# Four-layer mixed network: attention, feed-forward, expert routing, gated recurrence and windowed attention

A Trainium2 kernel in raw Bass, and a series of changes to it. Each change is traced through the code, then its result is given.

The kernel keeps 256 tokens of width 1024 in `X`, with a transposed copy in `XT`, and runs two post-norm layers and then two pre-norm layers. TensorE multiplies high and low `float32r` halves of weights and activations, VectorE and ScalarE evacuate PSUM pairs handed out by `pair` and returned by `freed`, and weights pass through a ring filled by DMA. Temporary tiles come from one `arena` through `take`, and resetting `Area.at` reuses its bytes. Instructions are emitted with tokens of the instructions they must wait for, and generators placed in `lanes` are advanced by `pump()` between weight loads. In `window`, eight units of four heads rotate through three slots of `Ls`, `Ds` and `PTs`, and `mt` collects the token of each unit's write to `XT`.

## The inputs

The reference program's inputs, by name, type and shape:

~~~text
x: float32 [1, 256, 1024]
rel_bias: float32 [32, 4]
w_in: float32 [2, 1024, 2240]
mla_q_norm: float32 [2, 384]
mla_kv_norm: float32 [2, 256]
mla_w_uq: float32 [2, 384, 768]
mla_w_uk: float32 [2, 256, 512]
mla_w_uv: float32 [2, 256, 512]
diff_lambda: float32 [2, 4, 64]
diff_norm: float32 [2, 128]
w_o: float32 [2, 1024, 1024]
ln1_g: float32 [2, 1024]
ln1_b: float32 [2, 1024]
ln2_g: float32 [2, 1024]
ln2_b: float32 [2, 1024]
ffn_w_gate: float32 [1, 1024, 2816]
ffn_w_up: float32 [1, 1024, 2816]
ffn_w_down: float32 [1, 2816, 1024]
moe_router: float32 [1, 1024, 8]
moe_w_gate: float32 [1, 8, 1024, 3584]
moe_w_up: float32 [1, 8, 1024, 3584]
moe_w_down: float32 [1, 8, 3584, 1024]
p_2: float32 [2, 1, 256, 256]
positions_2: int32 [1, 256]
norm_mix_2: float32 [2, 1024]
norm_ffn_2: float32 [2, 1024]
norm_ple_2: float32 [2, 1024]
hy_w_in_2: float32 [1, 1024, 3080]
hy_b_in_2: float32 [1, 3080]
rg_conv_w_2: float32 [1, 4, 512]
rg_conv_b_2: float32 [1, 512]
rg_w_a_2: float32 [1, 8, 64, 64]
rg_b_a_2: float32 [1, 512]
rg_w_x_2: float32 [1, 8, 64, 64]
rg_b_x_2: float32 [1, 512]
rg_lambda_2: float32 [1, 512]
ml_conv_w_2: float32 [1, 4, 1024]
ml_conv_b_2: float32 [1, 1024]
ml_norm_2: float32 [1, 512]
hy_w_out_2: float32 [1, 1024, 1024]
at_w_qkv_2: float32 [1, 1024, 1536]
at_q_norm_2: float32 [1, 64]
at_k_norm_2: float32 [1, 64]
at_sinks_2: float32 [1, 16]
at_w_out_2: float32 [1, 1024, 1024]
ff_w_up_2: float32 [2, 1024, 6144]
ff_conv_w_2: float32 [2, 3, 3072]
ff_conv_b_2: float32 [2, 3072]
ff_w_down_2: float32 [2, 3072, 1024]
ple_w_gate_2: float32 [2, 1024, 1024]
ple_w_proj_2: float32 [2, 256, 1024]
~~~

## The kernel

This version passes the check below. Parts that the changes do not touch are left out, as marked.

~~~python
import math
from contextlib import ExitStack
import numpy as np
import concourse.bass as bass
from concourse import mybir
ALU = mybir.AluOpType
ACT = mybir.ActivationFunctionType
F = mybir.dt.float32
I32 = mybir.dt.int32
FR = mybir.dt.float32r
AX = mybir.AxisListType.X
P = 128
STOP = 99
CAP = 128
NS = 3
NU = 6
NX = 3
AREA = 14336
NEG = -1e30
ALPHA = 4 ** 0.25
HEAD = [0, 2, 1, 3]
GELU_C = math.sqrt(2.0 / math.pi)
CONSTS = [("ident", 128), ("ones", 256), ("tri", 128), ("iota", 256), ("bd2", 2), ("rot", 128), ("anti", 128), ("fold", 128),
          ("maskM", 256), ("maskW", 256), ("cos1", 256), ("oh", 384), ("sel4", 512), ("tri8", 64), ("invf", 1)]
SMALLS = [("qn0", 3), ("qn1", 3), ("kvn0", 2), ("kvn1", 2), ("dn0", 1), ("dn1", 1),
          ("g10", 8), ("g11", 8), ("b10", 8), ("b11", 8), ("g20", 8), ("g21", 8), ("b20", 8), ("b21", 8),
          ("router", 64), ("nm0", 8), ("nm1", 8), ("nf0", 8), ("nf1", 8), ("np0", 8), ("np1", 8),
          ("bin", 24), ("bif", 2), ("wif", 64), ("rcw", 16), ("rcb", 4), ("rwa", 256), ("rwx", 256), ("rba", 4), ("rbx", 4),
# ... lines 29 to 36 left out
def const_array():
# ... lines 38 to 48 left out
    put("iota", np.tile(np.arange(256), (P, 1)))
# ... lines 50 to 79 left out
    put("tri8", np.tile((np.arange(8)[None, :] < np.arange(8)[:, None]).reshape(1, 64), (P, 1)))
# ... lines 81 to 83 left out
class Prog:
# ... lines 85 to 91 left out
    def sem(self, name):
        s = self.ctx.enter_context(self.nc.semaphore(name))
# ... lines 94 to 176 left out
def program(nc, ctx, pr, d, out, plan, listed):
    def sb(name, shape, dt=F):
        return ctx.enter_context(nc.sbuf_tensor(name, shape, dt))
    V, A, G, T = nc.vector, nc.scalar, nc.gpsimd, nc.tensor
    def v(fn, args, *after, **kw):
        return pr.op("V", fn, args, after, kw)
    def a(fn, args, *after, **kw):
        return pr.op("A", fn, args, after, kw)
    def g(fn, args, *after, **kw):
        return pr.op("G", fn, args, after, kw)
    def mm(o, lhsT, rhs, start, stop, *after, inc=False, **kw):
        kw = dict(kw, start=start, stop=stop)
        return pr.op("T", T.matmul, (o, lhsT, rhs), after, kw, inc=inc)
    def act(o, i, func, *after, **kw):
        return pr.op("A", A.activation, (o, i, func), after, kw)
    def tt(o, x, y, op, *after):
        return v(V.tensor_tensor, (o, x, y, op), *after)
    def ts(o, x, s1, s2, op0, op1, *after):
        if op1 is None:
            return v(V.tensor_scalar, (o, x, s1, None, op0), *after)
        return v(V.tensor_scalar, (o, x, s1, s2, op0, op1), *after)
    def stt(o, x, s, y, op0, op1, *after):
        return v(V.scalar_tensor_tensor, (o, x, s, y, op0, op1), *after)
# ... lines 200 to 203 left out
    MUL, ADD, SUB, MAX, MIN = ALU.mult, ALU.add, ALU.subtract, ALU.max, ALU.min
    coff, cn = offsets(CONSTS)
    soff, sn = offsets(SMALLS)
    CT = sb("consts", [P, cn])
    SM = sb("smalls", [P, sn])
    X = sb("X", [P, 2, 1024])
    XT = sb("XT", [P, 8, 256])
    LG = sb("LG", [P, 2, 1024])
    RAW = sb("raw", [P, NS, 2048])
    WH = sb("wh", [P, NU, 1024], FR)
    WL = sb("wl", [P, NU, 1024], FR)
    XH = sb("xh", [P, 8, 256], FR)
    XL = sb("xl", [P, 8, 256], FR)
    YH = sb("yh", [P, 5, 256], FR)
    YL = sb("yl", [P, 5, 256], FR)
    Tz = sb("Tz", [P, 4, 256])
    CS = sb("CS", [P, 2, 256])
    SC = sb("SC", [P, 1024])
    AR = sb("arena", [P, AREA])
    PSM = ctx.enter_context(nc.psum_tensor("psum", [P, 8, 512], F))
    def C(name):
        o, n = coff[name]
        return CT[:, o:o + n]
    def S(name):
        o, n = soff[name]
        return SM[:, o:o + n]
# ... lines 230 to 232 left out
    def take(*shape):
        n = int(np.prod(shape))
        o = Area.at
        Area.at += n
        assert Area.at <= AREA, Area.at
        w = AR[:, o:o + n]
        if len(shape) == 2:
            return w.rearrange("p (a b) -> p a b", a=shape[0])
        if len(shape) == 3:
            return w.rearrange("p (a b c) -> p a b c", a=shape[0], b=shape[1])
        return w
    free = [[] for _ in range(8)]
    turn = [0]
    held = set()
    def pair(fixed=None, hold=False):
        while fixed is None and turn[0] % 4 in held:
            turn[0] += 1
        i = turn[0] % 4 if fixed is None else fixed
        if fixed is None:
            turn[0] += 1
        if hold:
            held.add(i)
        return i, PSM[:, 2 * i:2 * i + 2, :].rearrange("p a b -> p (a b)"), free[2 * i] + free[2 * i + 1]
    def freed(i, *tokens):
        held.discard(i)
        free[2 * i] = list(tokens)
        free[2 * i + 1] = list(tokens)
# ... lines 260 to 313 left out
    def ahead():
        while (ring["out"] < NU and ring["fetched"] < len(plan) and plan[ring["fetched"]] is not None
               and (ring["half"] is not None or not ring["busy"][ring["m"] % len(ring["raws"])])):
            fetch()
    def load(src, shape, by="cols"):
        listed.append((src, shape, by))
        if plan is None:
# ... lines 321 to 335 left out
    def fewer_raws():
        q = ring["m"] % len(ring["raws"])
        assert ring["half"] is None or q < NS
        ring["m"] = q if q < NS else 0
        assert not any(ring["busy"][NS:])
        del ring["raws"][NS:], ring["raw"][NS:], ring["busy"][NS:]
# ... lines 342 to 348 left out
    def release(s, *tokens):
        if plan is None:
            return
        if isinstance(s, tuple):
            ring["raw"][s[1]] = list(tokens)
            ring["busy"][s[1]] = False
            return
        ring["free"][s] = list(tokens)
        ring["out"] -= 1
# ... lines 358 to 365 left out
    def load_ln(gn, bn, after):
        pr.dma("A", s_ln, LG[:, 0, :], d[gn].partition_broadcast(P), after)
        return pr.dma("A", s_ln, LG[:, 1, :], d[bn].partition_broadcast(P), after)
    def rsqrt(dst, val, w, *after):
        x1, hv = w
        t = ts(x1.bitcast(I32), val.bitcast(I32), 1, None, ALU.logical_shift_right, None, *after)
# ... lines 372 to 377 left out
        return t
    def log1p_neg_exp(dst, x, w, *after):
        e, s, q = w
        t = ts(s, x, -1.0, None, MUL, None, *after)
# ... lines 382 to 391 left out
        return tt(dst, dst, s, MUL, t)
    def row_scales(groups, inv_n, eps, heads, *after, at=256):
        w = len(groups) * heads
        i, ps, fr = pair()
        last = None
        for t in range(2):
            for n, chunks in enumerate(groups):
                for c, sq in enumerate(chunks):
                    o = ps[:, t * w + n * heads:t * w + (n + 1) * heads]
                    last = mm(o, sq[:, t * P:(t + 1) * P], C("bd2") if heads == 2 else ones[:, 0:1], c == 0,
                              c == len(chunks) - 1, fr, *after, inc=(t == 1 and n == len(groups) - 1 and c == len(chunks) - 1))
        val, r, w1, w2 = (SC[:, o:o + 2 * w] for o in (at, at + 2 * w, at + 4 * w, at + 6 * w))
        tk = None
        if isinstance(inv_n, list):
            pv = ps[:, 0:2 * w].rearrange("p (t n) -> p t n", t=2)
            vv = val.rearrange("p (t n) -> p t n", t=2)
            for n, (x, y) in enumerate(zip(inv_n, eps)):
                tk = ts(vv[:, :, n], pv[:, :, n], x, y, MUL, ADD, last)
        else:
            tk = ts(val, ps[:, 0:2 * w], inv_n, eps, MUL, ADD, last)
        freed(i, tk)
        tk = rsqrt(r, val, (w1, w2), tk)
        return r.rearrange("p (t n) -> p t n", t=2), tk
# ... lines 415 to 423 left out
    def gemm_a(ps, w, c0, x, kn, *after, inc=True):
        tk = None
        for k in range(kn):
            wh, wl = w[0][:, k, c0:c0 + P], w[1][:, k, c0:c0 + P]
            mm(ps, wh, x[0][:, k, :], k == 0, False, *after, XW[k] if x is XX else None)
            mm(ps, wh, x[1][:, k, :], False, False)
            tk = mm(ps, wl, x[0][:, k, :], False, k == kn - 1, inc=inc and k == kn - 1)
        return tk
    def step_b(ps, x, w, first, last, *after, inc=False):
        mm(ps, x[0], w[0], first, False, *after)
        mm(ps, x[0], w[1], False, False)
# ... lines 435 to 460 left out
    XX, YY = (XH, XL), (YH, YL)
    XW = [[] for _ in range(8)]
    def splits(src, k0, n, *after):
        o = []
        for k in range(k0, k0 + n, 2):
            th, tl = split(XH[:, k:k + 2, :], XL[:, k:k + 2, :], src[:, k:k + 2, :], after)
            XW[k] = XW[k + 1] = [th, tl]
            o += [th, tl]
        return o
    def to_xT(Z, tz, scale, bias, *after):
        outs = []
        for b in range(2):
# ... lines 473 to 481 left out
            for k in (0, 2, 1, 3):
                kk = 4 * b + k
                o, s = XT[:, kk, :], ps[:, k * 256:(k + 1) * 256]
                sc = scale[:, kk:kk + 1]
                if k < 2:
                    bb = {} if bias is None else {"bias": bias[:, kk:kk + 1]}
                    x = act(o, s, ACT.Identity if bias is not None else ACT.Copy, tk, *after, scale=sc, **bb)
                elif bias is None:
                    x = ts(o, s, sc, None, MUL, None, tk, *after)
                else:
                    x = ts(o, s, sc, bias[:, kk:kk + 1], MUL, ADD, tk, *after)
                tks.append(x)
            freed(i, *tks)
            outs += splits(XT, 4 * b, 2, tks[0], tks[2]) + splits(XT, 4 * b + 2, 2, tks[1], tks[3])
        return outs
    def layer_norm(banks, tb, gb, gT, bT, base, free_src):
        st = SC[:, 0:24].rearrange("p (t h s) -> p t h s", t=2, h=2)
        mv = SC[:, 24:28].rearrange("p (t s) -> p t s", t=2)
        rs, w1, w2, nb, va = (SC[:, o:o + 2] for o in (28, 30, 32, 34, 36))
        Z = take(2, 1024)
        tags, bt = [], []
        for t in range(2):
            for h in range(2):
                z = Z[:, t, h * 512:(h + 1) * 512]
                if banks is not None:
                    x = stt(z, X[:, t, h * 512:(h + 1) * 512], ALPHA, banks(t, h), MUL, ADD, tb(t, h))
                    tags.append(x)
                else:
                    z = base[:, t, h * 512:(h + 1) * 512]
                    x = tb(t, h)
                bt.append(v(V.bn_stats, (st[:, t, h, :], z), x))
        if banks is not None:
            free_src(tags)
        else:
            Z = base
        for t in range(2):
            x = v(V.bn_aggr, (mv[:, t, :], st[:, t, :, :]), *bt)
            x = ts(va[:, t:t + 1], mv[:, t, 1:2], 1e-5, None, ADD, None, x)
        x = rsqrt(rs, va, (w1, w2), x)
        x0 = v(V.scalar_tensor_tensor, (nb[:, 1:2], mv[:, 1, 0:1], -1.0, rs[:, 1:2], MUL, MUL), x)
        z1 = act(Z[:, 1, :], Z[:, 1, :], ACT.Identity, x0, scale=rs[:, 1:2], bias=nb[:, 1:2])
        z0 = ts(Z[:, 0, :], Z[:, 0, :], mv[:, 0, 0:1], rs[:, 0:1], SUB, MUL, x)
        tXT = to_xT(Z, [z0, z1], gT, bT)
        y = []
        for t, z in ((0, z0), (1, z1)):
            u = g(G.tensor_tensor, (X[:, t, :], Z[:, t, :], LG[:, 0, :], MUL), z, gb)
            y.append(g(G.tensor_tensor, (X[:, t, :], X[:, t, :], LG[:, 1, :], ADD), u))
        return y, tXT
    def rms_in(tx, gT, *after):
        Z = take(2, 1024)
        va, rs, w1, w2 = (SC[:, o:o + 2] for o in (42, 44, 46, 48))
        ss = SC[:, 50:54].rearrange("p (t h) -> p t h", t=2)
        tk = []
        for t in range(2):
            for h in range(2):
                c = slice(h * 512, (h + 1) * 512)
                tk.append(act(Z[:, t, c], X[:, t, c], ACT.Square, tx[(2 * t + h) if len(tx) == 4 else t], *after,
                              accum_out=ss[:, t, h:h + 1]))
        x = tt(va, ss[:, :, 0], ss[:, :, 1], ADD, *tk)
        x = ts(va, va, 1.0 / 1024, 1e-6, MUL, ADD, x)
        x = rsqrt(rs, va, (w1, w2), x)
        z0 = ts(Z[:, 0, :], X[:, 0, :], rs[:, 0:1], None, MUL, None, x)
        z1 = act(Z[:, 1, :], X[:, 1, :], ACT.Copy, x, scale=rs[:, 1:2])
        return to_xT(Z, [z0, z1], gT, None)
    def bias_table(R4, TB):
# ... lines 547 to 561 left out
        return x
    def trig(an, kk):
        x = vcopy(an, POS[:, :], tP)
        x = ts(an, an, C("invf"), None, MUL, None, x, tC)
        for n in range(2):
            rr = CS[:, n, :]
            y = ts(kk, an, 1.0 / (2 * math.pi), 0.25 if n == 0 else 0.0, MUL, ADD, x)
            y = ts(kk, kk, 12582912.0, -12582912.0, ADD, ADD, y)
            y = stt(rr, kk, -6.28125, an, MUL, ADD, y)
            y = stt(rr, kk, -0.0019340515136718750, rr, MUL, ADD, y)
            y = stt(rr, kk, -(2 * math.pi - 6.28125 - 0.0019340515136718750), rr, MUL, ADD, y)
            if n == 0:
                y = ts(rr, rr, math.pi / 2, None, ADD, None, y)
            y = ts(rr, rr, 3.1415925, -3.1415925, MIN, MAX, y)
            x = act(rr, rr, ACT.Sin, y)
        return x
    def soft(u, L, bias_ap, scale, tlog, psidx, ps, W, sink=None):
        base = 64 + 16 * (u % 8)
        nm, sm = SC[:, base:base + 4], SC[:, base + 4:base + 8]
# ... lines 581 to 601 left out
    def diags(D, r, factor, *after):
# ... lines 603 to 608 left out
        return tk
    def pT(u, parts, t, PT, W, *after):
        i, ps, fr = pair()
        tk = None
# ... lines 613 to 627 left out
    def mixer1(l):
# ... lines 629 to 632 left out
        QT, QR, KT, DQ, DK = take(4, 256), take(4, 256), take(4, 256), take(4, 256), take(4, 256)
        KR = take(256)
        VM, DV = take(2, 512), take(2, 512)
        CC = take(5, 256)
        MT = XT
        Ls = [take(4, 256) for _ in range(3)]
        SQ = AR[:, Area.at - 2048:Area.at - 768].rearrange("p (a b) -> p a b", a=5)
# ... lines 640 to 653 left out
        c1 = vcopy(CC[:, 4, :], p1[:, 0:256], k1)
        q1 = act(SQ[:, 4, :], CC[:, 4, :], ACT.Square, c1)
        KC = Ls[0][:, 0, :]
        ckr = tt(KC, p1[:, 256:512], C("cos1"), MUL, k1)
        cdq = acopy(DQ[:, 0:2, :].rearrange(flat), p1[:, 512:1024], k1)
        freed(i1, c1, ckr, cdq)
        x = act(lam[:, 2:4], pL[:, 0:2], ACT.Exp, kL)
        freed(iL, x)
        x = tt(lam[:, 4:5], lam[:, 3:4], lam[:, 2:3], SUB, x)
        tlam = ts(lam[:, 4:5], lam[:, 4:5], -lam0, None, ADD, None, x)
        nlam = lam[:, 4:5]
        N = {}
        def latent_norm():
            r, tr = row_scales([[SQ[:, c, :] for c in range(3)], [SQ[:, c, :] for c in (3, 4)]],
                               [1.0 / 384, 1.0 / 256], [1e-6, 1e-6], 1, q0, q1)
            yield
            yield
            i4, p4, f4 = pair()
            spread(p4[:, 0:256], r, 0, 1, f4, tr, inc=False)
            k4 = spread(p4[:, 256:512], r, 1, 1, tr)
            kf = mm(p4[:, 512:768], C("fold"), KC, True, True, ckr, inc=True)
            tn = []
            for c in range(5):
                sc = S(f"qn{l}")[:, c:c + 1] if c < 3 else S(f"kvn{l}")[:, c - 3:c - 2]
                rb = p4[:, 0:256] if c < 3 else p4[:, 256:512]
                tn.append(stt(CC[:, c, :], CC[:, c, :], sc, rb, MUL, MUL, k4, c0, c1, q0, q1))
            ckr2 = vcopy(KR, p4[:, 512:768], kf)
            freed(i4, tn[-1], ckr2)
            th, tl = split(YH[:, :, :], YL[:, :, :], CC, tn)
            N.update(tn=[th, tl], ckr=ckr2)
# ... lines 684 to 707 left out
        CK = (YH[:, 3:5, :], YL[:, 3:5, :])
# ... lines 709 to 722 left out
        def logits_mla(u, t, L, D):
            W = P * (t + 1)
# ... lines 725 to 733 left out
        def logits_diff(u, t, c, L, D):
            W = P * (t + 1)
# ... lines 736 to 745 left out
        def finish(u):
            parts, W, t, base = u
            PT = PTs[0]
# ... lines 749 to 751 left out
            VV = VM if base == 0 else DV
# ... lines 753 to 788 left out
        drain()
        def tail():
            finish((d0, P, 0, 4))
            d1.append(logits_diff(5, 1, 1, Ls[2], Ds[2]))
            sq = [act(SQ2[:, :, 0:P], MT[:, 4:8, 0:P], ACT.Square, mt[(4, 0)])]
            yield
            yield
            finish((d1, 256, 1, 4))
            sq.append(act(SQ2[:, :, P:256], MT[:, 4:8, P:256], ACT.Square, mt[(4, 1)]))
            yield
            r, tr = row_scales([[SQ2[:, h, :]] for h in range(4)], 1.0 / 128, 1e-5, 1, sq)
            yield
            i, ps, fr = pair()
            for h in range(4):
                tk = spread(ps[:, h * 256:(h + 1) * 256], r, h, 1, fr, tr, inc=h == 3)
            dn = SC[:, 220:221]
            x = ts(dn, S(f"dn{l}"), 1.0 - lam0, None, MUL, None)
            x = stt(MT[:, 4:8, :], MT[:, 4:8, :], dn, ps.rearrange("p (h x) -> p h x", h=4), MUL, MUL, tk, x, sq)
            freed(i, x)
            splits(XT, 4, 4, x)
# ... lines 809 to 812 left out
    def project(w, x, kn):
# ... lines 814 to 816 left out
        for g0 in range(0, kn, 2):
# ... lines 818 to 823 left out
            for k, t, h in order:
                s, ww, t0 = units[k]
                kk = g0 + k
                tks[(t, h)] = step_b(pp[t][1][:, h * 512:(h + 1) * 512], tuple(q[:, kk, t * P:(t + 1) * P] for q in x),
                                     tuple(q[:, 0, h * 512:(h + 1) * 512] for q in ww), kk == 0, kk == kn - 1, t0, fr,
                                     XW[kk] if x is XX else None, inc=k == 1 if last else (t == 1 and h == 1))
                if not last and t == 1 and h == 1:
                    release(s, tks[(1, 1)])
                    pump()
            if last:
                for s, _, _ in units:
                    release(s, tks[(1, 1)])
        return {(t, h): (pp[t][1][:, h * 512:(h + 1) * 512], tks[(t, h)]) for t in range(2) for h in range(2)}, [p[0] for p in pp]
    def ffn(wg, wu, wd, nf, hidden, side=None):
        y = [PSM[:, b, :] for b in range(4)]
        yf = [list(free[b]) for b in range(4)]
        pend = []
        def down(j, hT, th):
            last = 2 * j == nf - 2
            units = load(rows(wd, 2 * j, 2), (2, 1024), "rows")
            order = [(c, b) for b in range(4) for c in range(2)] if last else [(c, b) for c in range(2) for b in range(4)]
            tks = {}
            for c, b in order:
                sd, wdv, td = units[c]
                t, h = b // 2, b % 2
                tks[b] = step_b(y[b], tuple(q[:, c * 256 + t * P:c * 256 + (t + 1) * P] for q in hT),
                                tuple(q[:, 0, h * 512:(h + 1) * 512] for q in wdv), j == 0 and c == 0,
                                2 * j + c == nf - 1, th, td, yf[b], inc=c == 1 if last else b == 3)
                if not last and b == 3:
                    release(sd, tks[3])
            if last:
                for sd, _, _ in units:
                    release(sd, tks[3])
            hfree[j % 2] = tks[3]
            return tks
        for j in range(nf // 2):
            i = 2 + j % 2
            _, ps, fr = pair(i)
            for n, wn in enumerate((wg, wu)):
                for c, (s, ww, t0) in enumerate(load(cols(wn, j * 256, 256), (8, 256))):
                    tk = gemm_a(ps[:, n * 512 + c * 256:n * 512 + (c + 1) * 256], ww, 0, XX, 8, t0, fr)
                    release(s, tk)
            pend.append((j,) + hidden(j, ps, tk, i))
            if side is not None:
                side(j)
            if len(pend) > 1:
                tq = down(*pend.pop(0))
        tq = down(*pend.pop(0))
        return y, tq
    hfree = [None] * 4
    YHf = YH[:, 0:4, :].rearrange("p a b -> p (a b)")
    YLf = YL[:, 0:4, :].rearrange("p a b -> p (a b)")
    def swiglu_hidden(HT, TH):
        def f(j, ps, tk, i):
            k = j % 2
            h, q = HT[:, k, :], TH[:, k, :]
            hh, hl = YHf[:, k * 512:(k + 1) * 512], YLf[:, k * 512:(k + 1) * 512]
            x = act(q, ps[:, 0:512], ACT.Tanh, tk, scale=0.5)
            y = stt(q, q, 1.0, ps[:, 0:512], ADD, MUL, x)
            z = stt(h, q, 0.5, ps[:, 512:1024], MUL, MUL, y)
            freed(i, z)
            th, tl = split(hh, hl, h, [z, hfree[k]])
            return (hh, hl), [th, tl]
        return f
    def conv_hidden(l, HT, TH, CV):
        fw, fb = S(f"fcw{l}").rearrange("p (j c) -> p j c", j=3), S(f"fcb{l}")
        def f(j, ps, tk, i):
# ... lines 891 to 911 left out
    def add_alpha_free(y):
        def fr(tags):
            for b in range(4):
                free[b] = [tags[b]]
        return fr
    def moe(xr, tXT, tLG):
        Area.at = 0
        NP = 256 // CAP
        ACC = take(2, 1024)
        XE = [take(8, CAP) for _ in range(2)]
        SE = [take(2, CAP) for _ in range(2)]
        SW = [take(2, CAP) for _ in range(2)]
        GT = [take(256) for _ in range(2)]
        YE = take(1024)
        HT = [take(2 * CAP) for _ in range(2)]
        TH = [take(2 * CAP) for _ in range(2)]
        L, pos, msk, gate, rank, s2 = (SC[:, 512 + 16 * n:528 + 16 * n] for n in range(6))
        T8 = SC[:, 608:624]
        gt = SC[:, 640:768]
        eq = SC[:, 768:896]
        sm = SC[:, 896:920]
        FL = sb("flag", [P, 8], I32)
        i, ps, fr = pair(2)
        for t in range(2):
            for k in range(8):
                tk = mm(ps[:, t * 8:(t + 1) * 8], XT[:, k, t * P:(t + 1) * P], S("router")[:, k * 8:(k + 1) * 8],
                        k == 0, k == 7, fr, tXT, inc=(t == 1 and k == 7))
        trouter = tk
        x = vcopy(L, ps[:, 0:16], tk)
# ... lines 941 to 983 left out
        def one_pass(p):
# ... lines 985 to 1029 left out
            for e in range(8):
# ... lines 1031 to 1033 left out
                def down(j, k, hT, th):
                    tk = None
                    for c, (sd, vd, td) in enumerate(load(rows(d["moe_d"][e], 2 * j, 2), (2, 1024), "rows")):
                        for h in range(2):
                            tk = step_b(PSM[0:CAP, 2 + h, :], tuple(q[:, c * CAP:(c + 1) * CAP] for q in hT),
                                        tuple(q[:, 0, h * 512:(h + 1) * 512] for q in vd), j == 0 and c == 0,
                                        j == 13 and c == 1, th, td, yf, inc=h == 1)
                        release(sd, tk)
                    st["h"][k] = tk
                    return tk
                for j in range(14):
# ... lines 1045 to 1054 left out
                    x = act(TH[k], gp, ACT.Tanh, tk, scale=0.5)
                    y = stt(TH[k], TH[k], 1.0, gp, ADD, MUL, x)
                    z = stt(HT[k], TH[k], 0.5, up, MUL, MUL, y)
                    free[k] = [z]
                    hh, hl = YHf[:, k * 256:(k + 1) * 256], YLf[:, k * 256:(k + 1) * 256]
                    pend.append((j, k, (hh, hl), list(split(hh, hl, HT[k], [z, st["h"][k]]))))
                    if len(pend) > 1:
                        tq = down(*pend.pop(0))
                    n += 1
                    if j == 3 and e > 0:
                        scatter(e - 1)
                    if j == 5 and e < 7:
                        select(e + 1)
                    if j == 8 and e < 7:
                        prepare(e + 1)
                tq = down(*pend.pop(0))
                st["xe"][b] = tk
                y1 = vcopy(YE[0:CAP, 0:512], PSM[0:CAP, 2, :], tq, st["yread"])
                y2 = acopy(YE[0:CAP, 512:1024], PSM[0:CAP, 3, :], tq, st["yread"])
                st["ye"] = [y1, y2]
# ... lines 1075 to 1080 left out
        for p in range(1, NP):
# ... lines 1082 to 1090 left out
            ring.update(old, used=ring["used"], fetched=ring["fetched"])
            for i in range(8):
                free[i] = fr[i]
            tacc.update(ta)
        if NX:
            fewer_raws()
        return layer_norm(None, lambda t, h: tacc[t], tLG, S("g21"), S("b21"), ACC, None)
    def conv(dst, src, w, c, b, *after):
        x = act(dst, src, ACT.Identity, *after, scale=w[:, 3, c:c + 1], bias=b)
        for s in range(1, 4):
            x = stt(dst[:, s:256], src[:, 0:256 - s], w[:, 3 - s, c:c + 1], dst[:, s:256], MUL, ADD, x)
        return x
    def recurrence_params():
        nsp, w1, w2, w3 = (SC[:, 976 + 4 * n:980 + 4 * n] for n in range(4))
        x = log1p_neg_exp(nsp, S("lam"), (w1, w2, w3))
        x = ts(w1, S("lam"), -1.0, 0.0, MUL, MAX, x)
        x = tt(nsp, nsp, w1, ADD, x)
        tns = ts(nsp, nsp, -4.0, None, MUL, None, x)
        hba, hbx, hmn = SC[:, 992:996], SC[:, 996:1000], SC[:, 1000:1004]
        tha = ts(hba, S("rba"), 0.5, None, MUL, None)
        thx = ts(hbx, S("rbx"), 0.5, None, MUL, None)
        thm = ts(hmn, S("mnorm"), 0.5, None, MUL, None)
        return nsp, tns, hba, tha, hbx, thx, hmn, thm
    def hybrid(tXT, params):
        nsp, tns, hba, tha, hbx, thx, hmn, thm = params
        w = d["hy_w"]
        XR, GR, QK, VV, OO = take(4, 256), take(4, 256), take(8, 256), take(2, 512), take(4, 256)
        XC, QC, MT = take(4, 256), take(8, 256), XT
        TR, TI, AA = take(4, 256), take(4, 256), take(4, 256)
        L, PT, D = QK[:, 0:4, :], QK[:, 4:8, :], take(4, 128)
        ROW = take(6, 256)
        flat = "p a b -> p (a b)"
        bn = S("bin")
        K = {}
        R = [ROW[0:4, n, :] for n in range(6)]
        def until(*names):
            while any(n not in K for n in names):
                yield
        def proj(name, dst, n0, col):
            i, ps, fr = pair(hold=True)
            for c in range(2):
                for n, (s, ww, t0) in enumerate(load(cols(w, col + c * 256, 256), (8, 256))):
                    tk = gemm_a(ps[:, (2 * c + n) * 256:(2 * c + n + 1) * 256], ww, 0, XX, 8, fr, t0)
                    release(s, tk)
                    pump()
            out = []
            for c in range(4):
                o, src, b = dst[:, c, :], ps[:, c * 256:(c + 1) * 256], bn[:, n0 + c:n0 + c + 1]
                if c >= 2:
                    out.append(act(o, src, ACT.Identity, tk, bias=b))
                else:
                    out.append(ts(o, src, b, None, ADD, None, tk))
            freed(i, *out)
            K["xx"] = tk
            K[name] = out
        def conv_silu(name, src, dst, c0, src_name):
            yield from until(src_name)
            mw = S("mcw").rearrange("p (j c) -> p j c", j=4)
# ... lines 1149 to 1158 left out
        def rows_chain():
# ... lines 1160 to 1169 left out
            t1 = tt(q, s, s, MUL, t)
            yield
            t = ts(dst, q, 2.0 / 19, 2.0 / 17, MUL, ADD, t1)
            for n in (15, 13, 11, 9, 7, 5, 3, 1):
                t = tt(dst, dst, q, MUL, t)
                t = ts(dst, dst, 2.0 / n, None, ADD, None, t)
                if n in (13, 9, 5):
                    yield
            x = tt(dst, dst, s, MUL, t)
            x = stt(R[5], R[1], 0.0, R[5], MIN, SUB, x)
            yield
            x = v(V.tensor_tensor_scan, (R[2], C("ones")[0:4, :], R[5], 0.0, MUL, ADD), x)
            x = tt(R[0], R[0], R[2], SUB, x, ri)
# ... lines 1183 to 1195 left out
        GC, EM = SC[:, 540:556], SC[:, 556:572]
        def unit(t, *names):
            yield from until("trow", "gc", "em", "q", "k", *names)
            W = P * (t + 1)
# ... lines 1200 to 1253 left out
        def recurrence():
# ... lines 1255 to 1261 left out
            for name, dst, hb, th in (("rwa", TR, hba, tha), ("rwx", TI, hbx, thx)):
                i, ps, fr = pair()
                wv = S(name).rearrange("p (c j) -> p c j", c=4)
                for c in range(4):
                    mm(ps[0:64, c * 256:(c + 1) * 256], wv[0:64, c, :], XC[0:64, c, :], True, True, fr, tc, inc=False)
                    tk = mm(ps[64:128, c * 256:(c + 1) * 256], wv[64:128, c, :], XC[64:128, c, :], True, True, inc=c == 3)
                o = [act(dst[:, c, :], ps[:, c * 256:(c + 1) * 256], ACT.Tanh, tk, th, scale=0.5, bias=hb[:, c:c + 1])
                     for c in range(4)]
                freed(i, *o)
                gate_t.append(o)
            yield
            for c in range(4):
                x = ts(TR[:, c, :], TR[:, c, :], 1.0, nsp[:, c:c + 1], ADD, MUL, gate_t[0], tns)
            xi = stt(TI, TI, 1.0, XC, ADD, MUL, gate_t[1], tc)
            yield from until("gr")
            y = act(AA.rearrange(flat), GR.rearrange(flat), ACT.Square, K["gr"])
            y = ts(AA, AA, 0.044715, 1.0, MUL, ADD, y)
            y = tt(AA, AA, GR, MUL, y)
            y = act(AA.rearrange(flat), AA.rearrange(flat), ACT.Tanh, y, scale=GELU_C)
            yield
            tgelu = stt(GR, AA, 1.0, GR, ADD, MUL, y)
# ... lines 1283 to 1286 left out
            x = stt(TR, XC, 1.0, TR, ADD, MUL, x, xt)
            x = act(TR.rearrange(flat), TR.rearrange(flat), ACT.Sqrt, x, scale=-1.0)
            yield
            x = stt(TI, TI, 0.5, TR, MUL, MUL, x, xi)
# ... lines 1291 to 1299 left out
        lanes[1] += [conv_silu("q", QK[:, 0:4, :], QC[:, 0:4, :], 0, "q0"),
                     conv_silu("k", QK[:, 4:8, :], QC[:, 4:8, :], 4, "k0"), recurrence()]
        proj("q0", QK[:, 0:4, :], 8, 1024)
        wif = S("wif").rearrange("p (k n) -> p k n", k=8)
        i, ps, fr = pair()
        for m in range(2):
            for k in range(8):
                tk = mm(ps[0:4, m * 256:(m + 1) * 256], wif[:, k, 4 * m:4 * m + 4], XT[:, k, :], k == 0, k == 7, fr, tXT,
                        inc=m == 1 and k == 7)
        ri = ts(R[0], ps[0:4, 0:256], S("bif")[0:4, 0:1], None, ADD, None, tk)
        rf = ts(R[1], ps[0:4, 256:512], S("bif")[0:4, 1:2], None, ADD, None, tk)
        freed(i, ri, rf)
        K["rows"] = (ri, rf)
        proj("k0", QK[:, 4:8, :], 12, 1536)
        proj("xr", XR, 0, 0)
        i, ps, fr = pair(hold=True)
        tk = gemm_b2([ps[:, 0:512], ps[:, 512:1024]],
                     [(w[n * 512:(n + 1) * 512, 2048:2560].rearrange("(k p) n -> p k n", p=P), 4) for n in range(2)],
                     512, XX, 0, fr)
        K["v"] = tt(VV, ps.rearrange("p (t n) -> p t n", t=2), BV[:, :].unsqueeze(1).to_broadcast([P, 2, 512]), ADD, tk, tBV)
        freed(i, K["v"])
        proj("gr", GR, 4, 512)
        proj("oo", OO, 20, 2560)
        while "low" not in K:
            pump()
    def window():
        w = d["at_w"]
        QB, SQ = take(12, 256), take(12, 256)
        VV, MT = take(2, 256), XT
        Ls = [take(4, 256) for _ in range(3)]
        Ds = [take(4, 128) for _ in range(3)]
        PTs = [take(4, 256) for _ in range(3)]
        flat = "p a b -> p (a b)"
        rc, rq, rr, tqk = {}, {}, {}, {}
        def qk(n):
            i, ps, tk = four_a(w, n * 512, XX)
# ... lines 1336 to 1341 left out
        def norm(n):
            q4 = QB[:, 4 * n:4 * n + 4, :]
            i, ps, fr = pair()
            for c in range(4):
                tk = spread(ps[:, c * 256:(c + 1) * 256], rr[n][0], c, 2, fr, rr[n][1], inc=c == 3)
            gn = S("aqn") if n < 2 else S("akn")
            rc[n] = stt(q4, q4, gn, ps.rearrange("p (c x) -> p c x", c=4), MUL, MUL, tk, rc[n])
            freed(i, rc[n])
        def rope(n):
            q4, s4 = QB[:, 4 * n:4 * n + 4, :], SQ[:, 4 * n:4 * n + 4, :]
            i, ps, fr = pair()
            for c in range(2):
                tk = mm(ps[:, c * 512:(c + 1) * 512], C("rot"), q4[:, 2 * c:2 * c + 2, :].rearrange(flat), True, True,
                        fr, rc[n], inc=c == 1)
            y = tt(s4, ps.rearrange("p (c x) -> p c x", c=4), CS[:, 1, :].unsqueeze(1).to_broadcast([P, 4, 256]), MUL, tk,
                   rr[n][1], early["trig"])
            freed(i, y)
            z = tt(q4, q4, CS[:, 0, :].unsqueeze(1).to_broadcast([P, 4, 256]), MUL, rc[n], tk)
            tqk[n] = tt(q4, q4, s4, ADD, y, z)
        qk(2)
        qk(0)
        scales(2)
# ... lines 1364 to 1378 left out
        def start(u):
            gr, t = u // 2, u % 2
            W = P * (t + 1)
            L, D = Ls[u % 3], Ds[u % 3]
            i, ps, fr = pair()
            for j in range(4):
                h = 4 * gr + HEAD[j]
                o = 64 * (h % 2)
                c0 = (j // 2) * 512 + (j % 2) * W
                tk = mm(ps[:, c0:c0 + W], QB[o:o + 64, h // 2, t * P:(t + 1) * P], QB[o:o + 64, 8 + gr, 0:W],
                        True, True, fr, tqk[gr // 2], tqk[2], inc=j == 3)
            m = C("maskW")[:, 256 - W:256].unsqueeze(1).to_broadcast([P, 2, W])
            r, z = soft(u, L[:, :, 0:W], m, 0.125, tk, i,
                        ps.rearrange("p (b x) -> p b x", b=2)[:, :, 0:2 * W].rearrange("p b (h x) -> p b h x", h=2), W,
                        sink=(nsk[:, 4 * gr:4 * gr + 4], S("sinks")[:, 4 * gr:4 * gr + 4]))
            return [(L, D, diags(D, r, None, z))], W, t, gr, u
        def end(q):
            parts, W, t, gr, u = q
            PT = PTs[u % 3]
            x = pT(0, parts, t, PT, W, ptr[u % 3])
            i, ps, fr = pair()
            for j in range(4):
                h = HEAD[j]
                o = 64 * (h % 2)
                for kb in range(W // P):
                    tk = mm(ps[o:o + 64, (h // 2) * P:(h // 2 + 1) * P], VV[:, kb, gr * 64:(gr + 1) * 64],
                            PT[:, j, kb * P:(kb + 1) * P], kb == 0, kb == W // P - 1, fr, x, tv,
                            inc=(j == 3 and kb == W // P - 1))
            ptr[u % 3] = tk
            z = acopy(MT[:, 2 * gr:2 * gr + 2, t * P:(t + 1) * P], ps[:, 0:256].rearrange("p (h x) -> p h x", h=2), tk)
            freed(i, z)
            mt.append(z)
        units = [start(0), start(1)]
        norm(1)
        for u in range(2, 6):
            if u == 3:
                rope(1)
            units.append(start(u))
            end(units[u - 2])
        splits(XT, 0, 4, mt[0:4])
        for u in (6, 7):
            units.append(start(u))
            end(units[u - 2])
        end(units[6])
        end(units[7])
        splits(XT, 4, 4, mt[4:8])
    tXT = splits(XT, 0, 4, tX0)
    if plan is not None:
        fetch()
    tXT += splits(XT, 4, 4, tX0)
    if plan is not None:
        ahead()
    tX = pr.dma("A", s_x, X[:, :, :], d["x"].rearrange("(t p) n -> p t n", p=P))
    POS = sb("pos", [P, 256], I32)
    s_p = pr.sem("p")
    tP = pr.dma("A", s_p, POS[:, :], d["positions"].partition_broadcast(P))
    BV = sb("bv", [P, 512])
    tBV = pr.dma("A", s_p, BV[:, :], d["b_v"].partition_broadcast(P))
    tP = tBV
    xr = [tX]
    def finish_out(toks):
        t = pr.dma("S", s_o, out.rearrange("(t p) n -> p t n", p=P), X[:, :, :], toks)
        pr.wait("S", [t])
    stage = 0
    for l in range(2):
        tLG = load_ln(f"ln1_g{l}", f"ln1_b{l}", xr)
        state["pt"] = None
        mixer1(l)
        res, idx = project(d[f"w_o{l}"], XX, 8)
        Area.at = 0
        def fsrc(tags):
            freed(idx[0], tags[0], tags[1])
            freed(idx[1], tags[2], tags[3])
        xr, tXT = layer_norm(lambda t, h: res[(t, h)][0], lambda t, h: [res[(t, h)][1], xr], tLG,
                             S(f"g1{l}"), S(f"b1{l}"), None, fsrc)
        state["xt"] = tXT
        stage += 1
        if STOP == stage:
            return finish_out(xr)
        tLG = load_ln(f"ln2_g{l}", f"ln2_b{l}", xr)
        for k in range(4):
            hfree[k] = None
        if l == 0:
            HT, TH = take(2, 512), take(2, 512)
            AN, KK = take(256), take(256)
            def side(j):
                if j == 3:
                    early["params"] = recurrence_params()
                if j == 6:
                    early["trig"] = trig(AN, KK)
            y, ty = ffn(d["ffn_g"], d["ffn_u"], d["ffn_d"], 22, swiglu_hidden(HT, TH), side)
            Area.at = 2048 + 2048
            xr, tXT = layer_norm(lambda t, h: y[2 * t + h], lambda t, h: [ty[2 * t + h], xr], tLG, S("g20"), S("b20"), None,
                                 add_alpha_free(y))
        else:
            xr, tXT = moe(xr, tXT, tLG)
        state["xt"] = tXT
        stage += 1
        if STOP == stage:
            return finish_out(xr)
    for l in range(2):
        Area.at = 0
        tXT = rms_in(xr, S(f"nm{l}"), tXT)
        Area.at = 0
        if l == 0:
            hybrid(tXT, early["params"])
        else:
            window()
        res, idx = project(d[f"w_out{l}"], XX, 8)
        xr2 = []
        for t in range(2):
            for h in range(2):
                xs = X[:, t, h * 512:(h + 1) * 512]
                xr2.append(tt(xs, xs, res[(t, h)][0], ADD, res[(t, h)][1], xr))
        freed(idx[0], xr2[0], xr2[1])
        freed(idx[1], xr2[2], xr2[3])
        xr = xr2
        stage += 1
        if STOP == stage:
            return finish_out(xr)
        Area.at = 0
        tXT = rms_in(xr, S(f"nf{l}"), tXT)
        state["xt"] = tXT
        for k in range(4):
            hfree[k] = None
        HT, TH, CV = take(2, 512), take(2, 512), take(2, 512)
        wu = d[f"ff_up{l}"]
        y, ty = ffn(wu[:, 0:3072], wu[:, 3072:6144], d[f"ff_down{l}"], 24, conv_hidden(l, HT, TH, CV))
        xr2 = []
        for t in range(2):
            for h in range(2):
                xs = X[:, t, h * 512:(h + 1) * 512]
                xr2.append(tt(xs, xs, y[2 * t + h], ADD, ty[2 * t + h], xr))
                free[2 * t + h] = [xr2[-1]]
        xr = xr2
        stage += 1
        if STOP == stage:
            return finish_out(xr)
        Area.at = 8192
        tXT = rms_in(xr, S(f"np{l}"), tXT)
        Area.at = 0
        TG = take(2, 1024)
        res, idx = project(d[f"ple_g{l}"], XX, 8)
        tg = {}
        for h in range(2):
            for t in range(2):
                tg[(t, h)] = act(TG[:, t, h * 512:(h + 1) * 512], res[(t, h)][0], ACT.Tanh, res[(t, h)][1], scale=0.5)
        for t in range(2):
            freed(idx[t], tg[(t, 0)], tg[(t, 1)])
        uq = load(cols(d[f"pT{l}"], 0, 256), (2, 256))
        up = load(cols(d[f"ple_p{l}"], 0, 1024), (2, 1024))
        xr2 = []
        for t in range(2):
            i, ps, fr = pair()
            for h in range(2):
                for k in range(2):
                    tk = step_b(ps[:, h * 512:(h + 1) * 512], tuple(q[:, k, :] for q in uq[t][1]),
                                tuple(q[:, k, :] for q in up[h][1]), k == 0, k == 1, fr, uq[t][2], up[h][2],
                                inc=h == 1 and k == 1)
            x = stt(TG[:, t, :], TG[:, t, :], 1.0, ps, ADD, MUL, tk, tg[(t, 0)], tg[(t, 1)])
            freed(i, x)
            xr2.append(stt(X[:, t, :], TG[:, t, :], 0.5, X[:, t, :], MUL, ADD, x, xr))
        for q in uq + up:
            release(q[0], tk)
        xr = xr2
        stage += 1
        if STOP == stage:
            return finish_out(xr)
    finish_out(xr)
def _layout(inp):
    g = {k: np.asarray(v) for k, v in inp.items()}
    x = g["x"][0]
    arr = {"x": x, "xT": x.T, "consts": const_array(), "positions": g["positions_2"][0],
           "b_v": g["hy_b_in_2"][0, 2048:2560]}
    ffn = {}
    for l in range(2):
        w = g["w_in"][l]
# ... lines 1556 to 1618 left out
def kernel(**inputs):
# ... lines 1620 to 1623 left out
    for name, v in _layout(inputs).items():
        a = np.ascontiguousarray(v)
        arrays[f"in_{name}"] = a
        d[name] = nc.dram_tensor(f"in_{name}", a.shape, mybir.dt.from_np(a.dtype), kind="ExternalInput").ap()
    d["scratch"] = nc.dram_tensor("scratch", (4, 384), F, kind="Internal").ap()
    out = nc.dram_tensor("out_0", (256, 1024), F, kind="ExternalOutput").ap()
# ... lines 1630 to 1633 left out
~~~

## The check

Each version is built for the chip and then run in the instruction-level simulator with its race detector on. The run must end, and the outputs must be finite and agree with the reference within bounds. A version can fail by a data race (a PSUM bank conflict among them), a semaphore race, a deadlock, NaN or inf, wrong values, a read of memory that it has not written, or a refusal by the build. The simulator fills memory that was never written with NaN and refuses most reads of bytes that still belong to an earlier tile.

## Change 1, to the kernel above

~~~diff
--- before.py
+++ after.py
@@ -1318,6 +1318,7 @@
                      512, XX, 0, fr)
         K["v"] = tt(VV, ps.rearrange("p (t n) -> p t n", t=2), BV[:, :].unsqueeze(1).to_broadcast([P, 2, 512]), ADD, tk, tBV)
         freed(i, K["v"])
+        proj("xr", XR, 0, 0)
         proj("gr", GR, 4, 512)
         proj("oo", OO, 20, 2560)
         while "low" not in K:
@@ -1354,7 +1355,7 @@
                 tk = mm(ps[:, c * 512:(c + 1) * 512], C("rot"), q4[:, 2 * c:2 * c + 2, :].rearrange(flat), True, True,
                         fr, rc[n], inc=c == 1)
             y = tt(s4, ps.rearrange("p (c x) -> p c x", c=4), CS[:, 1, :].unsqueeze(1).to_broadcast([P, 4, 256]), MUL, tk,
-                   rr[n][1], early["trig"])
+                   rr[n][1])
             freed(i, y)
             z = tt(q4, q4, CS[:, 0, :].unsqueeze(1).to_broadcast([P, 4, 256]), MUL, rc[n], tk)
             tqk[n] = tt(q4, q4, s4, ADD, y, z)
@@ -1410,7 +1411,7 @@
             mt.append(z)
         units = [start(0), start(1)]
         norm(1)
-        for u in range(2, 6):
+        for u in range(2, 8):
             if u == 3:
                 rope(1)
             units.append(start(u))
~~~

This change adds a `proj("xr", XR, 0, 0)` after the `K["v"]` step, drops `early["trig"]` from `rope`, and widens `window`'s first unit loop to `range(2, 8)`. Two things are to be checked: whether every write to `XR` is ordered against the lane reading `XR`, and whether each `end` finds its own unit's data in `Ls` and `Ds`.

`proj("xr", XR, 0, 0)` already stands ahead of the `gemm_b2` step. The added call multiplies the same `XX` by the same columns 0 to 511, adds the same bias columns, and stores chunks 0 and 1 from VectorE and 2 and 3 from ScalarE, as the first call does. It stores the same values again, and what breaks the run lies in `window`.

There, slots go by `u % 3`. After `range(2, 8)` units 0 to 5 have been ended and slots 0, 1, 2 hold units 6, 7, 5. The loop `for u in (6, 7)` starts both units again and calls `end(units[4])` and `end(units[5])` a second time. Unit 4 finds unit 7's data in slot 1 and overwrites `MT[:, 4:6, 0:128]` wrongly.

The tokens show what is met first. `mt` grows to ten entries, in the order 0, 1, 2, 3, 4, 5, 4, 5, 6, 7. `splits(XT, 4, 4, mt[4:8])` stops at index 7. Unit 7's `acopy` writes columns 128 to 255 of chunks 6 and 7, its token is `mt[9]`, and the split reads `XT[:, 6:8, :]` without waiting for it. That is a data race, raised during the run, while the wrong values would show only in the final comparison.

Verdict: it fails with a data race.

Result: the version failed with a data race.

~~~text
RaceCondition: Single-core race (core 0)
READ(XT) without proper synchronization with prior op WRITE(XT) which is Activation instruction #1133, but this READ is only synchronized with Activation instructions through #1132.
Prior Instruction I-27880 : ACT Activation wait:S[done_T]>=867 out=[dt.float32@XT_set+1664:[[2048, 128], [256, 2], [1, 128]]] in=[dt.float32@psum_set+2048:[[4096, 128], [1, 256]], 0, 1, 0] func=ActivationFunctionType.Copy  update:S[done_A]++1
Current Instruction I-27886 : ACT Activation out=[dt.float32r@xh_set+1536:[[2048, 128], [1, 512]]] in=[dt.float32@XT_set+1536:[[2048, 128], [1, 512]], 0, 1, 0] func=ActivationFunctionType.Copy  update:S[done_A]++1
~~~

## Change 2, to the kernel above

~~~diff
--- before.py
+++ after.py
@@ -10,7 +10,6 @@
 FR = mybir.dt.float32r
 AX = mybir.AxisListType.X
 P = 128
-STOP = 99
 CAP = 128
 NS = 3
 NU = 6
@@ -494,7 +493,7 @@
             freed(i, *tks)
             outs += splits(XT, 4 * b, 2, tks[0], tks[2]) + splits(XT, 4 * b + 2, 2, tks[1], tks[3])
         return outs
-    def layer_norm(banks, tb, gb, gT, bT, base, free_src):
+    def layer_norm(banks, tb, gb, gT, bT, base, free_src, transposed=True):
         st = SC[:, 0:24].rearrange("p (t h s) -> p t h s", t=2, h=2)
         mv = SC[:, 24:28].rearrange("p (t s) -> p t s", t=2)
         rs, w1, w2, nb, va = (SC[:, o:o + 2] for o in (28, 30, 32, 34, 36))
@@ -521,6 +520,14 @@
         x0 = v(V.scalar_tensor_tensor, (nb[:, 1:2], mv[:, 1, 0:1], -1.0, rs[:, 1:2], MUL, MUL), x)
         z1 = act(Z[:, 1, :], Z[:, 1, :], ACT.Identity, x0, scale=rs[:, 1:2], bias=nb[:, 1:2])
         z0 = ts(Z[:, 0, :], Z[:, 0, :], mv[:, 0, 0:1], rs[:, 0:1], SUB, MUL, x)
+        if not transposed:
+            y = []
+            for t, h in ((0, 0), (0, 1), (1, 0), (1, 1)):
+                c, z = slice(h * 512, (h + 1) * 512), (z0, z1)[t]
+                f, op = (g, G.tensor_tensor) if (t, h) == (1, 1) else (v, V.tensor_tensor)
+                u = f(op, (X[:, t, c], Z[:, t, c], LG[:, 0, c], MUL), z, gb)
+                y.append(f(op, (X[:, t, c], X[:, t, c], LG[:, 1, c], ADD), u))
+            return y, [z0, z1]
         tXT = to_xT(Z, [z0, z1], gT, bT)
         y = []
         for t, z in ((0, z0), (1, z1)):
@@ -1096,7 +1103,7 @@
             fewer_raws()
         return layer_norm(None, lambda t, h: tacc[t], tLG, S("g21"), S("b21"), ACC, None)
     def conv(dst, src, w, c, b, *after):
-        x = act(dst, src, ACT.Identity, *after, scale=w[:, 3, c:c + 1], bias=b)
+        x = ts(dst, src, w[:, 3, c:c + 1], b, MUL, ADD, *after)
         for s in range(1, 4):
             x = stt(dst[:, s:256], src[:, 0:256 - s], w[:, 3 - s, c:c + 1], dst[:, s:256], MUL, ADD, x)
         return x
@@ -1173,7 +1180,7 @@
             for n in (15, 13, 11, 9, 7, 5, 3, 1):
                 t = tt(dst, dst, q, MUL, t)
                 t = ts(dst, dst, 2.0 / n, None, ADD, None, t)
-                if n in (13, 9, 5):
+                if n in (11, 5):
                     yield
             x = tt(dst, dst, s, MUL, t)
             x = stt(R[5], R[1], 0.0, R[5], MIN, SUB, x)
@@ -1273,6 +1280,7 @@
             for c in range(4):
                 x = ts(TR[:, c, :], TR[:, c, :], 1.0, nsp[:, c:c + 1], ADD, MUL, gate_t[0], tns)
             xi = stt(TI, TI, 1.0, XC, ADD, MUL, gate_t[1], tc)
+            yield
             yield from until("gr")
             y = act(AA.rearrange(flat), GR.rearrange(flat), ACT.Square, K["gr"])
             y = ts(AA, AA, 0.044715, 1.0, MUL, ADD, y)
@@ -1392,10 +1400,13 @@
                         ps.rearrange("p (b x) -> p b x", b=2)[:, :, 0:2 * W].rearrange("p b (h x) -> p b h x", h=2), W,
                         sink=(nsk[:, 4 * gr:4 * gr + 4], S("sinks")[:, 4 * gr:4 * gr + 4]))
             return [(L, D, diags(D, r, None, z))], W, t, gr, u
-        def end(q):
+        def turned(q):
             parts, W, t, gr, u = q
             PT = PTs[u % 3]
-            x = pT(0, parts, t, PT, W, ptr[u % 3])
+            return pT(0, parts, t, PT, W, ptr[u % 3])
+        def end(q, x):
+            parts, W, t, gr, u = q
+            PT = PTs[u % 3]
             i, ps, fr = pair()
             for j in range(4):
                 h = HEAD[j]
@@ -1413,14 +1424,17 @@
         for u in range(2, 6):
             if u == 3:
                 rope(1)
+            x = turned(units[u - 2])
             units.append(start(u))
-            end(units[u - 2])
+            end(units[u - 2], x)
         splits(XT, 0, 4, mt[0:4])
         for u in (6, 7):
+            x = turned(units[u - 2])
             units.append(start(u))
-            end(units[u - 2])
-        end(units[6])
-        end(units[7])
+            end(units[u - 2], x)
+        x6, x7 = turned(units[6]), turned(units[7])
+        end(units[6], x6)
+        end(units[7], x7)
         splits(XT, 4, 4, mt[4:8])
     tXT = splits(XT, 0, 4, tX0)
     if plan is not None:
@@ -1439,7 +1453,6 @@
     def finish_out(toks):
         t = pr.dma("S", s_o, out.rearrange("(t p) n -> p t n", p=P), X[:, :, :], toks)
         pr.wait("S", [t])
-    stage = 0
     for l in range(2):
         tLG = load_ln(f"ln1_g{l}", f"ln1_b{l}", xr)
         state["pt"] = None
@@ -1452,9 +1465,6 @@
         xr, tXT = layer_norm(lambda t, h: res[(t, h)][0], lambda t, h: [res[(t, h)][1], xr], tLG,
                              S(f"g1{l}"), S(f"b1{l}"), None, fsrc)
         state["xt"] = tXT
-        stage += 1
-        if STOP == stage:
-            return finish_out(xr)
         tLG = load_ln(f"ln2_g{l}", f"ln2_b{l}", xr)
         for k in range(4):
             hfree[k] = None
@@ -1473,9 +1483,6 @@
         else:
             xr, tXT = moe(xr, tXT, tLG)
         state["xt"] = tXT
-        stage += 1
-        if STOP == stage:
-            return finish_out(xr)
     for l in range(2):
         Area.at = 0
         tXT = rms_in(xr, S(f"nm{l}"), tXT)
@@ -1493,9 +1500,6 @@
         freed(idx[0], xr2[0], xr2[1])
         freed(idx[1], xr2[2], xr2[3])
         xr = xr2
-        stage += 1
-        if STOP == stage:
-            return finish_out(xr)
         Area.at = 0
         tXT = rms_in(xr, S(f"nf{l}"), tXT)
         state["xt"] = tXT
@@ -1511,9 +1515,6 @@
                 xr2.append(tt(xs, xs, y[2 * t + h], ADD, ty[2 * t + h], xr))
                 free[2 * t + h] = [xr2[-1]]
         xr = xr2
-        stage += 1
-        if STOP == stage:
-            return finish_out(xr)
         Area.at = 8192
         tXT = rms_in(xr, S(f"np{l}"), tXT)
         Area.at = 0
@@ -1541,9 +1542,6 @@
         for q in uq + up:
             release(q[0], tk)
         xr = xr2
-        stage += 1
-        if STOP == stage:
-            return finish_out(xr)
     finish_out(xr)
 def _layout(inp):
     g = {k: np.asarray(v) for k, v in inp.items()}
~~~

This change removes `STOP`, adds an unused `transposed` option to `layer_norm`, moves `conv`'s first tap to the Vector engine, retimes yields in `rows_chain` and `recurrence`, and splits `turned` out of `end`, ahead of `start`. Two things are to be checked: whether `PTs`, `Ls` and `Ds` slots keep each unit's data until its last read, and whether `conv`'s first write of `dst` is ordered after its inputs and earlier users.

`turned(units[u - 2])` reads slot `(u - 2) % 3` and the `start(u)` behind it fills slot `u % 3`, which differs. That slot belonged to unit u − 3, whose `turned` was issued one trip earlier, ahead of `start(u)`'s logits matmuls. By the Trainium skill's "TensorE: Matmul & The Clock Gate", matmuls complete in program order, so the `tk` handed to `soft` lies after those reads of `Ls` and `Ds`. For `PTs`, `pT` receives `ptr[u % 3]`: `turned(units[3])` at u = 5 gets the token `end` left for unit 0 at u = 2. `x6` and `x7` use slots 0 and 1, whose readers, units 3 and 4, were ended at u = 5 and u = 6. Every slot keeps its data.

In `conv`, `ts` takes the same `*after` as inputs' guard, and each `stt` waits for `x`. `XC` and `QC` together begin at arena word 6144, over the second half of `YE`, over `HT` and `TH`, and over part of a raw weight buffer that `more_raws` adds. VectorE itself ran `y1 = vcopy(...)` after `tq`, hence after the last hidden splits, and `bn_stats` after `tacc`. Both scalars are fp32. The tap is ordered, and its value differs by rounding at most.

Verdict: it passes the check.

Result: the version passed the check.

## Change 3, on top of change 2

~~~diff
--- before.py
+++ after.py
@@ -1101,9 +1101,9 @@
             tacc.update(ta)
         if NX:
             fewer_raws()
-        return layer_norm(None, lambda t, h: tacc[t], tLG, S("g21"), S("b21"), ACC, None)
+        return layer_norm(None, lambda t, h: tacc[t], tLG, S("g21"), S("b21"), ACC, None, transposed=False)
     def conv(dst, src, w, c, b, *after):
-        x = ts(dst, src, w[:, 3, c:c + 1], b, MUL, ADD, *after)
+        x = act(dst, src, ACT.Identity, *after, scale=w[:, 3, c:c + 1], bias=b)
         for s in range(1, 4):
             x = stt(dst[:, s:256], src[:, 0:256 - s], w[:, 3 - s, c:c + 1], dst[:, s:256], MUL, ADD, x)
         return x
@@ -1180,7 +1180,7 @@
             for n in (15, 13, 11, 9, 7, 5, 3, 1):
                 t = tt(dst, dst, q, MUL, t)
                 t = ts(dst, dst, 2.0 / n, None, ADD, None, t)
-                if n in (11, 5):
+                if n in (13, 9, 5):
                     yield
             x = tt(dst, dst, s, MUL, t)
             x = stt(R[5], R[1], 0.0, R[5], MIN, SUB, x)
@@ -1280,7 +1280,6 @@
             for c in range(4):
                 x = ts(TR[:, c, :], TR[:, c, :], 1.0, nsp[:, c:c + 1], ADD, MUL, gate_t[0], tns)
             xi = stt(TI, TI, 1.0, XC, ADD, MUL, gate_t[1], tc)
-            yield
             yield from until("gr")
             y = act(AA.rearrange(flat), GR.rearrange(flat), ACT.Square, K["gr"])
             y = ts(AA, AA, 0.044715, 1.0, MUL, ADD, y)
~~~

This change makes `moe`'s `layer_norm` skip `to_xT`, update `X` in four pieces and return `[z0, z1]` as `tXT`, and restores the earlier `conv` and yields. Two things are to be checked: whether `rms_in`'s `Square` writes wait for all reads of `Z` in the bytes they share with `ACC`, and whether the returned tokens order every later use of `X`, `XT` and `state["xt"]`.

`ACC` is the first `take` in `moe`, words 0 to 2047, and `rms_in` places its `Z` there after `Area.at = 0`. In the new branch four multiplications each read one 512-column quarter of `Z`, three on VectorE and (1, 1) on GpSimd. Each add waits for its `u`, and its token becomes `y[2 * t + h]`. With four tokens, `rms_in` picks `tx[(2 * t + h) if len(tx) == 4 else t]`, so a `Square` writes a quarter only after the add that follows that quarter's one multiplication. `*after` adds `z0` and `z1`, the in-place writers. The bytes are free when `Square` writes them.

For `X`, the same tokens cover both writes of each quarter, and the later residual `tt` waits for all of `xr`. This `layer_norm` leaves `XT` alone. Its next writers, the copies in `rms_in`'s `to_xT`, wait for transposes issued behind the router matmuls that read `XT`, and matmuls complete in program order. `state["xt"]` holds `z0` and `z1`, which come after those router matmuls, and these waited for the earlier `tXT`. `gemm_a` then waits for `XW[k]`, renewed by the splits in `rms_in`. Every later use is ordered.

Verdict: it passes the check.

Result: the version passed the check.
